# A change to a kernel

A Trainium2 kernel in raw Bass. Each change is traced through the code before it is run; then its result is given, and at the end why.

## The inputs

From the reference program:

~~~python
D_MODEL = 1024
BATCH = 1
SEQ = 512
DEPTH = 2
N_A_LAYERS = DEPTH // 2
N_B_LAYERS = DEPTH - N_A_LAYERS
SSM_EXPAND = 2
D_INNER = SSM_EXPAND * D_MODEL
SSM_HEAD_DIM = 64
SSM_HEADS = D_INNER // SSM_HEAD_DIM
SSM_GROUPS = 4
SSM_STATE = 128
CONV_WIDTH = 4
CHUNK = 256
CONV_DIM = D_INNER + 2 * SSM_GROUPS * SSM_STATE
SSM_IN_DIM = D_INNER + CONV_DIM + SSM_HEADS
MLA_HEADS = 16
QK_NOPE = 64
QK_ROPE = 32
V_HEAD = 64
Q_LORA = 384
KV_LORA = 256
ROPE_BASE = 10000.0
Q_BLOCK = 128
MLA_IN_DIM = Q_LORA + MLA_HEADS * V_HEAD
EPS = 1e-6
DEPTH_2 = 1
GRID_W = 64
CTX_LEN = 256
HEAD_DIM = 128
N_Q_HEADS = 8
N_KV_HEADS = 2
Q_PER_KV = N_Q_HEADS // N_KV_HEADS
ROPE_THETA = 10000.0
GLA_HEADS = 4
GLA_DK = D_MODEL // (2 * GLA_HEADS)
GLA_DV = D_MODEL // GLA_HEADS
GLA_GATE_RANK = 16
GLA_GATE_NORM = 16.0
GLA_CHUNK = 64
D_FF = 4 * D_MODEL
N_CTX_GROUPS = 6
D_IN = int(sum(IN_SIZES))
IN_OFFSETS = tuple(int(o) for o in np.cumsum(IN_SIZES)[:-1])
_drawn_inputs = setup_inputs
def setup_inputs(seed=0):
    out = dict(first_inputs(seed))
    for name, value in second_inputs(seed + 1).items():
        if name != "x":
            out[name + "_2"] = value
    return out
def setup_inputs(seed=0):
    import zlib
    import numpy as np
    out = dict(_drawn_inputs(seed))
    spreads = {}
    factors = {'g_pre': 4.94,
     'ssm_conv_b': 5.26,
     'ssm_g_out': 7.669,
     'kv_g_in': 8.0,
     'kv_g_latent': 8.0,
     'mla_g_q': 8.0,
     'g_final': 5.455,
     'ctx_2': 3.895,
     'c_ctx_2': 3.172,
     'norm1_2': 8.0,
     'q_norm_2': 8.0,
     'k_norm_2': 8.0,
     'w_gk_fwd_2': 5.293,
     'b_gk_fwd_2': 27.152,
     'w_gk_bwd_2': 4.656,
     'b_gk_bwd_2': 24.318,
     'gla_norm_2': 26.761,
     'norm2_2': 17.282,
     'ssm_D': 3.173}
    for name, (base, spread) in spreads.items():
        noise = np.random.default_rng([zlib.crc32(name.encode()), seed]).standard_normal(out[name].shape)
        drawn = base * np.exp(spread * noise) if base else spread * noise
        out[name] = jnp.asarray(drawn.astype(out[name].dtype))
    for name, factor in factors.items():
        out[name] = (out[name] * factor).astype(out[name].dtype)
    return out
~~~

## The kernel

This version passes the check below. Parts that the changes do not touch are left out, as marked.

~~~python
import numpy as np
import concourse.bass as bass
from concourse import mybir
from concourse.alu_op_type import AluOpType as ALU
from contextlib import ExitStack, contextmanager
F32 = mybir.dt.float32
F32R = mybir.dt.float32r
BF16 = mybir.dt.bfloat16
I32 = mybir.dt.int32
U8 = mybir.dt.uint8
ACT = mybir.ActivationFunctionType
AX = mybir.AxisListType
P = 128
T = 512
TT = T // P
D = 1024
DC = D // P
# ... lines 18 to 30 left out
MH = 16
# ... lines 32 to 34 left out
QLC, KVC = QL // P, KVL // P
QUAD = 4
CTX = 256
TA = T + CTX
HD = 128
KVH, QH, QPK = 2, 8, 4
# ... lines 41 to 46 left out
q_unit = lambda j: j + 2 * KVH if j else KVH
# ... lines 48 to 73 left out
ADA_W = 4
# ... lines 75 to 81 left out
def _gla_fills():
    main = lambda h, d: [(("d", h, d), 0)]
    side = lambda h, d: [(("d", h, d), 1)]
# ... lines 85 to 104 left out
GLA_UNITS = [job for job, part in GLA_PIECES if part == 0 and job[0] != "d"]
def _gla_uses():
    uses, n = {}, [0, 0]
    for job, part in GLA_PIECES:
        kind, h, c = job
# ... lines 110 to 144 left out
SLOT = max(max(sizes) for _, _, _, sizes in UNITS.values())
# ... lines 146 to 161 left out
class Steps:
    def __init__(self, eng, sem):
        self.eng, self.sem, self.n, self.base = eng, sem, 0, 0
# ... lines 165 to 167 left out
    def wait(self):
        self.eng.wait_ge(self.sem, self.base + self.n)
# ... lines 170 to 175 left out
def _build(nc, ins, out):
    KB = 1024
    ctx = ExitStack()
    with ctx:
# ... lines 180 to 182 left out
        def at(name, shape, dtype, offset):
            size = int(np.prod(shape[1:])) * mybir.dt.size(dtype)
            assert offset + size <= SLAB, (name, offset + size)
            return nc.alloc_sbuf_tensor_at(name, shape, dtype, offset=base + offset)
# ... lines 187 to 195 left out
        sems, dve_steps, act_steps = {}, [], []
        def sem(name):
            if name not in sems:
                sems[name] = ctx.enter_context(nc.semaphore(name))
            return sems[name]
# ... lines 201 to 203 left out
        ah = fixed("ah", [P, DC, T], F32R)
        al = fixed("al", [P, DC, T], F32R)
# ... lines 206 to 215 left out
        wh = fixed("wh", [P, 2, SLOT], F32R)
        wl = fixed("wl", [P, 2, SLOT], F32R)
# ... lines 218 to 222 left out
        norm_v_at = fixed.at
# ... lines 224 to 247 left out
        ps = ctx.enter_context(nc.psum_tensor("ps", [P, 8, T], F32))
        def bank(n, parts=slice(0, P), cols=slice(0, T)):
            return ps[parts, n, cols]
        ARENA, ARENA_END = 155 * KB, 208 * KB
        rows_at = fixed.at
        after = Region(ARENA_END, SLAB)
# ... lines 254 to 258 left out
        rot = r("rot", [P, 2, T])
        q_rot = r("q_rot", [P, T])
        raw_loaded = [sem("raw_loaded0"), sem("raw_loaded1")]
        hi_ready, lo_ready, unit_done = sem("hi_ready"), sem("lo_ready"), sem("unit_done")
        acc_free = [sem("acc_free0"), sem("acc_free1")]
# ... lines 264 to 270 left out
        CREDIT = 2
# ... lines 272 to 282 left out
        ACC0 = {}
# ... lines 284 to 289 left out
        def unit(stage, i, n):
            first, per, _, _ = UNITS[stage]
            return first + i * per + n
        def slot(stage, n):
            first, per, trips, _ = UNITS[stage]
            assert trips == 1 or per % 2 == 0
            return (first + n) % 2
# ... lines 297 to 325 left out
        def unit_source(stage, i, n):
# ... lines 327 to 364 left out
            if stage == "gla":
                kind, h, c = GLA_UNITS[n]
# ... lines 367 to 374 left out
        def flat(tensor, s, size, k=None):
            v = tensor[:, s, 0:size]
            return v if k is None else v.rearrange("p (k m) -> p k m", k=k)
# ... lines 378 to 387 left out
        cum_saved = nc.dram_tensor("cum_saved", (NH, T), F32, kind="Internal").ap()
# ... lines 389 to 431 left out
        turn, red, red2 = (r2(name, [P, T]) for name in ("turn", "red", "red2"))
# ... lines 433 to 435 left out
        gates = r("gates", [P, DC, T])
# ... lines 437 to 453 left out
        def load_unit(sp, stage, i, n):
            s, size = slot(stage, n), UNITS[stage][3][n]
            src = unit_source(stage, i, n)
# ... lines 457 to 459 left out
        def load_ada(act, m):
# ... lines 461 to 466 left out
            src = ada[:, 2 * pair:2 * pair + 2, block * (ADA_W * P):(block + 1) * (ADA_W * P)]
# ... lines 468 to 531 left out
        def accumulate(dst, w_hi, w_lo, x_hi, x_lo, before=None, ks=None, low=None):
# ... lines 533 to 542 left out
        def project(dst, stage, n, x_hi, x_lo, k, m, cols=None, before=None, ks=None, low=None):
# ... lines 544 to 562 left out
        def norm_pe_summed(pe, name, src, b=NORM_BANK):
# ... lines 564 to 568 left out
        def square_chunk(act, name, src, s, gain=None):
# ... lines 570 to 587 left out
        def norm_squares(act, name, src, n=T, after=None, before=None, count=None):
# ... lines 589 to 611 left out
        def norm_act(act, name, src, width, n=T, after=None, b=NORM_BANK, eps=EPS, dst=rstd[:]):
# ... lines 613 to 615 left out
        def norm_high(act, name, dst, shift=None, n=T, at_=0, count=None):
# ... lines 617 to 624 left out
        def norm_dve(dve, name, src, gain, hi, lo, shift=None, n=T, at_=0, count=None):
# ... lines 626 to 679 left out
            pe.wait_ge(sem("dve_steps"), 2)
# ... lines 681 to 865 left out
        def act_mamba(act):
# ... lines 867 to 909 left out
            def gate(stage, i, g, c):
                if g:
                    act.wait_ge(sem("gated"), (g - 1) * 4 + c + 1)
                act.wait_ge(unit_done, unit(stage, i, 6 + c) + 1 + CREDIT)
                nc.scalar.activation(zs[:, c], bank(c % 2), ACT.Silu).then_inc(acc_free[c % 2], 1)
            def load_rows_of(pair):
# ... lines 916 to 919 left out
                src = cum_saved[2 * pair:2 * pair + 2].rearrange("(a h) t -> a h t", a=1).broadcast_to([P, 2, T])
# ... lines 921 to 957 left out
            def scale(g):
                act.wait_ge(sem("gsq_used"), g + 1 + AHEAD)
                nc.scalar.activation(norm_ln[:], bank(4), ACT.Ln, bias=EPS, scale=4.0 / DI).then_inc(sem("grstd"), 1)
                act.wait_ge(sem("grstd"), g * 2 + 1)
                nc.scalar.activation(bank(4), norm_ln[:], ACT.Exp, scale=-0.5).then_inc(sem("grstd"), 1)
# ... lines 963 to 1036 left out
            act.wait_ge(sem("turned"), 2)
# ... lines 1038 to 1050 left out
            st = Steps(dve, sem("dve_steps"))
# ... lines 1052 to 1075 left out
        def dve_mamba(dve):
# ... lines 1077 to 1139 left out
                    nc.vector.tensor_scalar(o[:], o[:], PI_IN, -PI_IN, ALU.min, ALU.max).then_inc(sem("turned"), 1)
# ... lines 1141 to 1153 left out
            def modulate(m):
# ... lines 1155 to 1160 left out
                for k in range(2):
                    if k:
                        st.wait()
# ... lines 1164 to 1173 left out
            def take_modulation(phase):
# ... lines 1175 to 1178 left out
                nc.vector.tensor_tensor(mod[:, phase * n:(phase + 1) * n], sums, bias, ALU.add).then_inc(sem("mod_taken"), 1)
# ... lines 1180 to 1204 left out
            def heads(g):
# ... lines 1206 to 1208 left out
                def take_y(pair):
                    dve.wait_ge(sem("y_ready"), g * 4 + pair + 1 + AHEAD)
                    nc.vector.scalar_tensor_tensor(xs[:, pair], xs[:, pair], dcol[:, g * 4 + pair:g * 4 + pair + 1], bank(6 + pair % 2),
                                                   ALU.mult, ALU.add).then_inc(sem("y_taken"), 1)
# ... lines 1213 to 1234 left out
            def sum_squares(g, parts):
                for p in parts:
# ... lines 1237 to 1239 left out
                    nc.vector.tensor_tensor(norm_sq[:, 0], norm_sq[:, 0], norm_sq[:, 1] if p == 1 else norm_v[:, p - 2],
                                            ALU.add).then_inc(sem("gsq_summed"), 1)
# ... lines 1242 to 1261 left out
            def output(stage, i, n0, w, halves=(0, 1)):
                for c in halves:
                    dve.wait_ge(*((unit_done, unit(stage, i, n0 + w) + 1 + CREDIT) if c else
                                  (sem("half_done"), 4 * (i if stage == "ssm" else GROUPS - 1) + w + 1)))
                    nc.vector.tensor_tensor(resid[:, 2 * w + c], resid[:, 2 * w + c], bank(c), ALU.add).then_inc(acc_free[c], 1)
# ... lines 1267 to 1311 left out
            def last_of_group(c):
                dve.wait_ge(*((unit_done, unit("ssm", GROUPS - 2, 13) + 1 + CREDIT) if c else (sem("half_done"), 4 * (GROUPS - 1))))
                nc.vector.tensor_tensor(resid[:, 6 + c], resid[:, 6 + c], bank(c), ALU.add).then_inc(acc_free[c], 1)
# ... lines 1315 to 1318 left out
            st.wait()
            st(nc.vector.tensor_tensor(gain1_final[:], gain1[:, :, 0], V(V_GFIN, DC), ALU.mult))
            st.wait()
# ... lines 1322 to 1332 left out
        HALVES = list(range(16, 32)) + list(range(16))
        QUADS = MH // QUAD
# ... lines 1335 to 1337 left out
        def pe_mla(pe):
# ... lines 1339 to 1377 left out
            def project_q(u, piece, ks=range(QLC)):
                s, m = slot("mla_q", u), QLC * QUAD * NOPE
                part, cols = (slice(m, m + QLC * P), slice(0, P)) if piece == 0 else (slice(0, m), slice((piece - 1) * P, piece * P))
                vh, vl = (w[:, s, part].rearrange("p (k n) -> p k n", k=QLC) for w in (wh, wl))
                if piece == 0:
                    unit_ready(pe, "mla_q", 0, u)
                b = piece % 2
                if ks[0] == 0:
                    pe.wait_ge(acc_free[b], ACC0["mla_q"][b] + (u if b else 2 * u + piece // 2) + 1)
                ins_ = accumulate(bank(b), [vh[:, k, cols] for k in range(QLC)], [vl[:, k, cols] for k in range(QLC)],
                           [bh[:, KVC + k] for k in range(QLC)], [bl[:, KVC + k] for k in range(QLC)],
                           before=norm_chunk(pe, "cq") if u == 0 and piece == 0 else None, ks=ks)
                if ks[-1] == QLC - 1:
                    ins_.then_inc(sem("q_projected") if piece < 2 else unit_done, 1)
            def scores(h):
                u, j = divmod(h, QUAD)
                pe.wait_ge(sem("k_roped"), 2 * u + 2)
                pe.wait_ge(sem("k_taken"), h + 1)
                pe.wait_ge(sem("q_taken"), h + 1)
                pe.wait_ge(sem("q_roped"), h + 1)
                if h == 0:
                    pe.wait_ge(sem("padded"), 2)
                for t in range(TT):
                    if h and t:
                        pe.wait_ge(sem("exp_done"), (h - 1) * TT + t + 1)
                    elif h:
                        pe.wait_ge(sem("exp_done"), (h - 1) * TT + 2)
                    b, at_ = SCORE_AT[t]
                    nc.tensor.matmul(bank(b)[:, at_:at_ + SEEN[t]], query(h, slice(0, P))[:, t * P:(t + 1) * P],
                                     keys[h % 2][:, h // 2, 0:SEEN[t]], start=True, stop=False)
                    ins_ = nc.tensor.matmul(bank(b)[:, at_ + t * P:at_ + SEEN[t]], ident_b[:], earlier_b[:], start=False, stop=True)
                    if t:
                        ins_.then_inc(sem("scores_ready"), 1)
            def turn_probs(h, part):
                tiles = TURNS[part]
                pe.wait_ge(sem("probs_ready"), h * TT + tiles[-1] + 1)
                if part < 2 and h == 0:
                    pe.wait_ge(sem("v_taken"), 2 * QUADS - 1 + part)
                elif part == 2:
                    pe.wait_ge(sem("probs_copied"), h * 3 + 1)
                else:
                    pe.wait_ge(sem("probs_copied"), h * 3 - part)
                n = 0
                for t in tiles:
                    for k in range(t + 1):
                        a = SEEN_AT[t] + k * P
                        ins_ = nc.tensor.transpose(bank(6 + part % 2)[:, n * P:(n + 1) * P], probs[:, h % 2, a:a + P], ident[:])
                        n += 1
                ins_.then_inc(sem("probs_turned"), 1)
            def outputs(pair):
# ... lines 1428 to 1435 left out
                ins_.then_inc(sem("o_ready"), 1)
            out_lows = {}
            def out_pieces(pieces):
                for n, ks in pieces:
                    if n not in out_lows:
                        out_lows[n] = unit_high(pe, "mla_out", 0, n)
                        pe.wait_ge(acc_free[n], ACC0["mla_out"][n] + 1)
                    for k in ks:
                        pe.wait_ge(sem("o_low"), k + 1)
# ... lines 1445 to 1450 stand in the diff
            project_q(0, 1)
# ... lines 1452 to 1460 stand in the diff
                    for piece, ks in Q_PARTS[h % QUAD]:
                        project_q(h // QUAD + 1, piece, ks)
                out_pieces(OUT_EARLY.get(h, ()))
                if h % 2 == 0 and h:
# ... lines 1465 to 1473 stand in the diff
                    pe.wait_ge(acc_free[n], i + (ACC0["mla_out"][n] + 1))
                    project(bank(n), "mla_out", n, chunk(ah), chunk(al), DC, P, low=low).then_inc(unit_done, 1)
        SCORE_AT = ((2, 0), (2, P), (3, 0), (4, 0))
# ... lines 1477 to 1483 stand in the diff
            def next_split(n):
                act.wait_ge(unit_done, unit("mla_in", 0, n) + 1 + CREDIT)
                split_ahead(act, "mla_in", 0, n)
# ... lines 1487 to 1520 left out
            def take_q(u, piece):
                act.wait_ge(*((sem("q_projected"), 2 * u + piece + 1) if piece < 2 else (unit_done, unit("mla_q", 0, u) + 1 + CREDIT)))
                if piece == 0:
                    if u:
                        act.wait_ge(sem("q_roped"), QUAD * u)
                    nc.scalar.activation(q_rot[:], bank(0), ACT.Copy, scale=MLA_SCALE).then_inc(acc_free[0], 1)
# ... lines 1527 to 1543 left out
            def copy_turned(h, part):
                act.wait_ge(sem("probs_turned"), h * 3 + part + 1)
                if part == 0 and h > 1:
                    act.wait_ge(sem("o_ready"), h // 2)
# ... lines 1548 to 1553 left out
            def gate_high(pair):
                act.wait_ge(sem("o_taken"), pair + 1)
                nc.scalar.activation(ah[:, pair], norm_v[:, 0], ACT.Copy).then_inc(sem("o_high"), 1)
            for u in range(QUADS):
                take_k(u)
                act.wait_ge(unit_done, unit("mla_kv", 0, u) + 1 + CREDIT)
# ... lines 1560 to 1565 left out
            for h in range(MH):
# ... lines 1567 to 1571 left out
                if h + 1 < MH:
                    exp(h + 1, 2)
                    exp(h + 1, 3)
                taken = Q_TAKEN[h % QUAD] if h // QUAD + 1 < QUADS else None
                if taken in (0, 1):
                    take_q(h // QUAD + 1, taken)
                copy_turned(h, 0)
                copy_turned(h, 1)
                if taken == 2:
                    take_q(h // QUAD + 1, taken)
# ... lines 1582 to 1588 stand in the diff
                    act.wait_ge(acc_free[n], i + (ACC0["mla_out"][n] + 2))
                    square_chunk(act, "final", col(resid, i * 2 + n), 0, vec[:, bass.ds(i * 2 + n + V_GFIN, 1)])
            done(act, 3)
        def head_tables(dve):
            st = dve_steps[0]
            st(nc.vector.stream_shuffle(gain_swap[:], vec[:, V_QN:V_QN + 2], HALVES))
            st.wait()
            for kind, (c, scale) in enumerate(((V_QN, HD ** -0.5), (V_KN, 1.0))):
                nc.vector.tensor_scalar(head_cs[:, kind, 0], axcos[:], V(c), scale, ALU.mult, ALU.mult)
                nc.vector.tensor_scalar(head_cs[:, kind, 1], axsin[:], gain_swap[:, kind:kind + 1], scale, ALU.mult,
                                        ALU.mult).then_inc(sem("head_tables"), 1)
        def dve_mla(dve):
            dve.sem_inc(norm_v_ready, 2 * DC)
            def take_in(n):
# ... lines 1603 to 1605 left out
                dve.wait_ge(unit_done, unit("mla_in", 0, n) + 1 + CREDIT)
# ... lines 1607 to 1610 left out
            sin, cos = rope_cs[:, 1], rope_cs[:, 0]
            def sum_ctx():
                first, acc = NORM_AT["ctx"][1], norm_v[:, 2, 0:CTX]
                for j in range(first, first + DC):
                    dve.wait_ge(norm_sq_ready, j + 1)
                    if j > first:
                        dve.wait_ge(norm_sq_used, j)
                        nc.vector.tensor_tensor(acc, acc, norm_sq[:, j % 2, 0:CTX], ALU.add).then_inc(norm_sq_used, 1)
# ... lines 1619 to 1622 left out
            def turn_pairs(src, R):
                st(nc.vector.stream_shuffle(rot[R, 1], src, HALVES))
                st(nc.vector.tensor_tensor(rot[R, 0], src, cos[R], ALU.mult))
                st.wait()
                st(nc.vector.tensor_tensor(rot[R, 1], rot[R, 1], sin[R], ALU.mult))
                st.wait()
# ... lines 1629 to 1659 left out
            def take_v(u):
                for two in range(2):
                    dve.wait_ge(*((sem("v_projected"), u + 1) if two == 0 else (unit_done, unit("mla_kv", 0, u) + 1 + CREDIT)))
                    nc.vector.tensor_copy(vals[:, 2 * two:2 * two + 2, u * QUAD * VH:(u + 1) * QUAD * VH],
# ... lines 1664 to 1672 stand in the diff
                    dve.wait_ge(sem("scores_ready"), 3 * (h + 1 - RING))
                nc.vector.tensor_tensor(query(h, ROPE_AT), rot[R, 0], rot[R, 1], ALU.add).then_inc(sem("q_roped"), 1)
            def top(h, t):
                b, at_ = SCORE_AT[t]
# ... lines 1677 to 1679 left out
            def divide(h, tiles):
# ... lines 1681 to 1683 left out
                st.wait()
# ... lines 1685 to 1689 left out
                    top(h, t)
            def gate(pair):
                dve.wait_ge(sem("o_ready"), pair + 1)
                if pair:
# ... lines 1694 to 1699 stand in the diff
                nc.vector.tensor_tensor(al[:, pair], norm_v[:, 0], ah[:, pair].bitcast(F32), ALU.subtract).then_inc(sem("o_low"), 1)
            for u in range(QUADS):
                spread_k(u)
                take_v(u)
# ... lines 1704 to 1706 left out
            turn_q(0)
            rope_q(0, 0)
            rope_q(0, 1)
            tops(0)
            rope_q(0, 2)
            rope_q(0, 3)
            divide(0, (0, 1))
            divide(0, (2, 3))
            for h in range(MH):
# ... lines 1716 to 1736 stand in the diff
                for n in range(2):
                    dve.wait_ge(unit_done, unit("mla_out", i, n) + 1 + CREDIT)
                    o = resid[:, bass.ds(i * 2 + n, 1)].rearrange("p a n -> p (a n)")
                    nc.vector.tensor_tensor(o, o, bank(n), ALU.add).then_inc(acc_free[n], 1)
# ... lines 1741 to 1743 left out
        def act_between(act):
            norm_act(act, "norm1", None, D, b=GAINED_BANK, eps=EPS * EPS)
            norm_high(act, "norm1", chunk(ah), lambda j: mod[:, j, 0:1])
            norm_act(act, "final", None, D, b=FINAL_BANK, dst=norm_sq[:, 1])
        def dve_between(dve):
            dve.wait_ge(sem("chunk_summed"), SUMMED_AT["final"] + DC + 1)
            nc.vector.scalar_tensor_tensor(norm_v[:, 2], norm_v[:, 1], EPS, norm_v[:, 2], ALU.mult, ALU.add).then_inc(sem("chunk_summed"), 1)
# ... lines 1751 to 1766 left out
        p_rstd = r("p_rstd", [P, TA])
        p_cos = r("p_cos", [P, T])
        p_sin = r("p_sin", [P, T])
        q_hi, q_lo = r("q_hi", [P, 2, T], F32R), at("q_lo", [P, 2, T], F32R, gos_at)
        k_hi, k_lo = (at(f"k_{n}", [P, KVH, TA], F32R, ARENA_END + k * KVH * TA * 4) for k, n in enumerate(("hi", "lo")))
        probs_at = r.at
        g_probs = r("g_probs", [P, 2, TA])
        probs_t_at = r.at
        g_probs_t = r("g_probs_t", [P, 2, KT, P])
        head_cs = r("head_cs", [P, 2, 2, T])
        g_nmax = r("g_nmax", [P, 2])
        g_rsum = r("g_rsum", [P, 2])
# ... lines 1779 to 1785 stand in the diff
        gla_at = r.at
        branch_gate = r("branch_gate", [P, T])
        branch_prod = r("branch_prod", [P, T])
        merged_hi, merged_lo = at("merged_hi", [P, DC, T], F32R, r.at), at("merged_lo", [P, DC, T], F32R, merged_at)
# ... lines 1790 to 1794 left out
        QK_ALL = T + TA
# ... lines 1796 to 1810 left out
        before, before_c, total, total_e = [], [], [], []
# ... lines 1812 to 1819 left out
        MID_BANKS = ((2, 3), (4, 5), (2, 3), (4, 5), (2, 3), (6, 7), (2, 3))
# ... lines 1821 to 1862 left out
        PROJECT = {1: range(0, 2), 2: range(2, 5), 3: range(5, DC)}
        GATE_AHEAD = {NQ - 7 + k: range(k, k + 1 + k // 6) for k in range(7)}
        score_bank = lambda n: 2 + 2 * (n % 2)
        K_BANKS = ((2, 1), (4, 5))
        k_cos = (k_feat[:, 0, 0:T], k_feat[:, 1, 0:T])
        q_at, k_at = (lambda j: j + KVH + 1 if j else 1), (lambda n: n + 2)
        split_q_at, split_k_at = (lambda j: j + (1, 2, 3)[min(j, 2)]), (lambda n: 2 * n + 2)
        def pe_gqa(pe):
# ... lines 1871 to 1873 left out
            def project_k(n):
                main, side = K_BANKS[n]
                if n == 0:
                    pe.wait_ge(acc_free[1], ACC0["gqa"][1] + 1)
# ... lines 1878 to 1880 left out
                project(bank(main), "gqa", K_UNIT + n, chunk(ah), chunk(al), DC, P, low=low).then_inc(sem("k_projected"), 1)
                project_ctx("gqa", K_UNIT + n, bank(side)[:, 0:CTX], P).then_inc(unit_done, 1)
            def sum_k(n):
# ... lines 1884 to 1886 left out
                nc.tensor.matmul(bank(7)[:, 0:CTX], ones[:], k_sq[n][:, T:TA], start=True, stop=True).then_inc(sem("k_sums"), 1)
# ... lines 1888 to 1905 left out
            def project_q(j, ks):
                if ks[0] == 0:
                    lows[KVH + j] = unit_high(pe, "gqa", 0, q_unit(j))
                    pe.wait_ge(acc_free[0], ACC0["gqa"][0] + 2 * j + 1)
                ins_ = project(bank(0), "gqa", q_unit(j), chunk(ah), chunk(al), DC, P, ks=ks, low=lows[KVH + j])
                if ks[-1] == DC - 1:
                    ins_.then_inc(unit_done, 1)
            def branch_gate_ahead(ks):
                if ks[0] == 0:
                    unit_ready(pe, "branch_a", 0, 0)
                    pe.wait_ge(acc_free[0], ACC0["branch_a"][0] + 1)
                ins_ = project(bank(0), "branch_a", 0, chunk(ah), chunk(al), DC, P, ks=ks)
                if ks[-1] == DC - 1:
# ... lines 1919 to 1924 stand in the diff
                b = score_bank(n)
                if n == 0:
                    pe.wait_ge(sem("gv_taken"), 3)
                if n == 0:
                    pe.wait_ge(sem("qk_low"), split_k_at(0))
                elif t == 0:
                    pe.wait_ge(sem("qk_low"), split_q_at(j))
                if n >= 2:
                    pe.wait_ge(sem("g_exp"), n - 1)
                tile = slice(t * P, (t + 1) * P)
                terms = ((q_hi, k_hi), (q_hi, k_lo), (q_lo, k_hi))
                for cols, dst in ((slice(0, T), bank(b)), (slice(T, TA), bank(b + 1)[:, 0:CTX])):
                    for k, (q, keys_) in enumerate(terms):
                        ins_ = nc.tensor.matmul(dst, q[:, j % 2, tile], keys_[:, j // QPK, cols], start=k == 0, stop=k == 2)
                ins_.then_inc(sem("g_scores"), 1)
            def turn_probs(n):
                pe.wait_ge(sem("g_probs_ready"), n + 1)
                pe.wait_ge(*((sem("g_copied"), n) if n else (sem("k_ln"), KVH)))
                for k in range(KT):
                    ins_ = nc.tensor.transpose(bank(6 + k // 4)[:, k % 4 * P:(k % 4 + 1) * P], g_probs[:, n % 2, k * P:(k + 1) * P], ident[:])
                ins_.then_inc(sem("g_turned"), 1)
            def outputs(n):
                j, t = divmod(n, TT)
                pe.wait_ge(sem("g_copied"), n + 1)
                if t == 0:
                    pe.wait_ge(acc_free[1], ACC0["gqa"][1] + 1 + j + 1)
# ... lines 1951 to 1969 left out
            project_q(0, range(DC))
            project_k(0)
            sum_q(0)
            project_k(1)
            sum_k(0)
            project_q(1, range(0, DC // 2))
# ... lines 1976 to 1988 stand in the diff
                turn_probs(n)
                if n:
                    outputs(n - 1)
            outputs(NQ - 1)
        def act_gqa(act):
            def take_k(n):
                main, side = K_BANKS[n]
                act.wait_ge(sem("k_projected"), MH // 2 + n + 1)
                nc.scalar.activation(k_sq[n][:, 0:T], bank(main), ACT.Square).then_inc(sem("k_squared"), 1)
                act.wait_ge(unit_done, unit("gqa", 0, K_UNIT + n) + 1 + CREDIT)
                nc.scalar.activation(k_sq[n][:, T:TA], bank(side)[:, 0:CTX], ACT.Square).then_inc(sem("k_squared"), 1)
# ... lines 2000 to 2002 left out
            def scale_k(n):
                act.wait_ge(sem("k_sums"), n + 1)
                nc.scalar.activation(k_rstd[n][:], ps[:, 6:8].rearrange("p b n -> p (b n)")[:, 0:TA], ACT.Ln, bias=EPS,
                                     scale=1.0 / HD).then_inc(sem("k_ln"), 1)
                act.wait_ge(sem("k_ln"), n + 1)
                nc.scalar.activation(k_rstd[n][:], k_rstd[n][:], ACT.Exp, scale=-0.5).then_inc(sem("qk_rstd"), 1)
            def take_q(j):
                act.wait_ge(unit_done, unit("gqa", 0, q_unit(j)) + 1 + CREDIT)
                if j:
                    act.wait_ge(sem("q_sums"), j)
                nc.scalar.activation(p_sq[:, 0:T], bank(0), ACT.Square).then_inc(sem("q_squared"), 1)
            def scale_q(j):
                act.wait_ge(sem("q_sums"), j + 1)
# ... lines 2016 to 2021 stand in the diff
                act.wait_ge(sem("qk_ready"), k_at(n))
                nc.scalar.activation(k_hi[:, n], k_feat[:, n], ACT.Copy).then_inc(sem("qk_high"), 1)
            def high_q(j):
# ... lines 2025 to 2059 left out
            nc.scalar.activation(lr_s[QUARTER[0], T:TA], bank(1, slice(0, 32), slice(0, CTX)), ACT.Copy).then_inc(sem("decay_high"), 1)
            act.wait_ge(unit_done, unit("lr", 0, 0) + 1 + CREDIT)
            nc.scalar.activation(lr_s[QUARTER[0], 0:T], bank(0, slice(0, 32)), ACT.Copy).then_inc(sem("decay_high"), 1)
            split_ahead(act, "lr", 0, 0)
            for half in range(2):
                act.wait_ge(unit_done, unit("gqa", 0, half) + 1 + CREDIT)
                split_ahead(act, "gqa", 0, half)
            take_q(0)
            split_ahead(act, "gqa", 0, q_unit(0))
            take_k(0)
            scale_q(0)
            take_k(1)
            high_q(0)
            scale_k(0)
# ... lines 2074 to 2079 stand in the diff
                if t == 1 and j:
# ... lines 2081 to 2087 stand in the diff
                copy_turned(n)
                if n == TT:
                    high_k(1)
                if t == 1 and j + 1 < QH:
                    high_q(j + 1)
                if t == 2 and j + 1 < QH:
                    split_ahead(act, "gqa", 0, q_unit(j + 1))
                if t == 3:
                    stack_high(j)
            split_ahead(act, "branch_a", 0, 0)
            high(QH - 1)
# ... lines 2099 to 2119 stand in the diff
                st.wait()
                nc.vector.tensor_tensor(k_feat[:, n, 0:T], k_cos[n], k_rstd[n][:, 0:T], ALU.mult)
                nc.vector.tensor_tensor(k_feat[:, n, T:TA], k_feat[:, n, T:TA], k_rstd[n][:, T:TA], ALU.mult).then_inc(sem("qk_ready"), 1)
            def low_k(n):
                dve.wait_ge(sem("qk_high"), split_k_at(n))
                nc.vector.tensor_tensor(k_lo[:, n], k_feat[:, n], k_hi[:, n].bitcast(F32), ALU.subtract).then_inc(sem("qk_low"), 1)
            def low_q(j):
# ... lines 2127 to 2133 stand in the diff
                turn(bank(0), 0, p_cos[:], acc_free[0])
            def turned_q(j):
                turned(0, p_cos[:], acc_free[0], ACC0["gqa"][0] + 2 * j + 2)
            def scale_q(j):
                dve.wait_ge(sem("qk_rstd"), q_at(j))
                st.wait()
                nc.vector.tensor_tensor(p_cos[:], p_cos[:], p_rstd[:, 0:T], ALU.mult).then_inc(sem("qk_ready"), 1)
            def take_v(part):
                dve.wait_ge(*((sem("gv_projected"), part + 1) if part < 2 else (unit_done, unit("gqa", 0, 1) + 1 + CREDIT)))
# ... lines 2143 to 2149 left out
            def scale(n):
                dve.wait_ge(sem("g_exp"), n + 1)
                st(nc.vector.reciprocal(g_rinv[:, n % 2:n % 2 + 1], g_rsum[:, n % 2:n % 2 + 1]))
                st.wait()
                nc.vector.tensor_scalar(g_probs[:, n % 2], g_probs[:, n % 2], g_rinv[:, n % 2:n % 2 + 1], None,
                                        ALU.mult).then_inc(sem("g_probs_ready"), 1)
# ... lines 2156 to 2158 left out
            def lr_low(k, b, cols, src):
                dve.wait_ge(sem("decay_high"), k + 1)
                nc.vector.tensor_tensor(lr_s[QUARTER[2], cols], src, lr_s[QUARTER[0], cols].bitcast(F32), ALU.subtract).then_inc(acc_free[b], 1)
# ... lines 2162 to 2165 left out
            lr_low(0, 1, slice(T, TA), bank(1, slice(0, 32), slice(0, CTX)))
# ... lines 2167 to 2169 left out
            turn_q(0)
            turned_q(0)
            scale_q(0)
            turn_k(0)
            turned_k(0)
            low_q(0)
# ... lines 2176 to 2198 stand in the diff
                    scale_q(j + 1)
                if t == 3 and j + 2 < QH:
                    turn_q(j + 2)
                if t == 3 and j < QH // 2:
                    gained(dve, 2 * j)
                    gained(dve, 2 * j + 1)
                elif t == 3 and j < QH // 2 + 2:
                    stack_low(j - QH // 2)
            low(QH - 1)
# ... lines 2208 to 2212 left out
        def pe_branch(pe, name):
# ... lines 2214 to 2222 left out
            for i in range(DC):
                for n in range(2):
# ... lines 2225 to 2228 left out
                    if name == "branch_a" and i == 0:
                        head_low = lambda k: pe.wait_ge(acc_free[1], ACC0["gqa"][1] + 2 + k + 1)
# ... lines 2231 to 2233 left out
                    if name == "branch_g" and i == 0 and n == 0:
# ... lines 2235 to 2237 left out
                        project(bank(0), name, 0, chunk(ah), chunk(al), DC, P, ks=range(DC // 2, DC)).then_inc(unit_done, 1)
# ... lines 2239 to 2249 left out
        def act_branch(act, name):
# ... lines 2251 to 2257 left out
            for i in range(DC):
                act.wait_ge(unit_done, i * 2 + (unit(name, 0, 0) + 1 + CREDIT))
# ... lines 2260 to 2265 left out
                act.wait_ge(unit_done, i * 2 + (unit(name, 0, 1) + 1 + CREDIT))
# ... lines 2267 to 2276 left out
        def dve_branch(dve, name, first):
# ... lines 2278 to 2283 left out
            def modulate_late(m):
# ... lines 2285 to 2292 left out
                for k in range(LATE_KS):
                    w, scale = ada_late[m % 3][:, k], c_act[:, half * LATE_KS + k, 0:1]
                    if k:
                        st.wait()
# ... lines 2297 to 2303 left out
            for i in range(DC):
                dve.wait_ge(unit_done, i * 2 + (unit(name, 0, 1) + 1 + CREDIT))
# ... lines 2306 to 2317 left out
                else:
                    nc.vector.tensor_tensor(merged[:, i], merged[:, i], branch_prod[:], ALU.add).then_inc(taken, 1)
# ... lines 2320 to 2323 left out
            if first:
# ... lines 2325 to 2327 left out
                st.wait()
# ... lines 2329 to 2347 left out
        def pe_gla(pe):
            lows = {}
            def piece(job, part):
                kind, h, c = job
# ... lines 2352 to 2367 left out
                if part:
                    ins_.then_inc(sem("gla_main") if kind in "kv" else unit_done, 1)
# ... lines 2370 to 2454 left out
        def act_gla(act):
            st = act_steps[0]
            mains = [job for job in GLA_UNITS if job[0] in "kv"]
            def evacuate(job, part):
                kind, h, c = job
# ... lines 2460 to 2470 left out
                if kind in "kv":
# ... lines 2472 to 2475 left out
                    elif part == 2:
                        act.wait_ge(unit_done, unit("gla", 0, n) + 1 + CREDIT)
                        nc.scalar.activation(dst[:, off + T:off + TA], bank(1)[:, 0:CTX], ACT.Copy).then_inc(acc_free[1], 1)
                        split_ahead(act, "gla", 0, n)
                elif part == 1:
                    act.wait_ge(unit_done, unit("gla", 0, n) + 1 + CREDIT)
# ... lines 2482 to 2824 left out
        def act_end(act):
# ... lines 2826 to 2833 left out
            def load_quarter(i, q):
# ... lines 2835 to 2839 left out
                src = mlp2[:, bass.ds(i, 1), k0:k0 + DC // 2, cols].rearrange("p a k n -> p (a k) n")
# ... lines 2841 to 2892 left out
        def dve_end(dve):
# ... lines 2894 to 2961 left out
            def take(i, r, t):
                tile, cols = quarter_of(r, t)
                dst, src = acc[:, tile, cols], bank(MID_BANKS[r][t])
# ... lines 2965 to 3071 left out
            sp.wait_ge(sem("dve_steps"), 1)
# ... lines 3073 to 3181 left out
~~~

## The check

Each version is built for the chip and then run in the instruction-level simulator with its race detector on. The run must end, and the outputs must be finite and agree with the reference within bounds. A version can fail by a data race, a semaphore race, a deadlock, NaN or inf, wrong values, a read of memory that it has not written, or a refusal by the build. The simulator fills memory that was never written with NaN and refuses most reads of bytes that still belong to an earlier tile.

## Change 1, to the kernel above

~~~diff
--- before.py
+++ after.py
@@ -1445,6 +1445,16 @@
                         ins_ = project(bank(n), "mla_out", n, chunk(ah), chunk(al), DC, P, ks=[k], low=out_lows[n])
                         if k == DC - 1:
                             ins_.then_inc(unit_done, 1)
+            def last_pieces(k):
+                weights = lambda w, n: flat(w, slot("mla_out", n), DC * P, DC)[:, k]
+                pe.wait_ge(sem("o_high"), k + 1)
+                for n in range(2):
+                    nc.tensor.matmul(bank(n), weights(wh, n), ah[:, k], start=False, stop=False)
+                    out_lows[n](k, P)
+                    nc.tensor.matmul(bank(n), weights(wl, n), ah[:, k], start=False, stop=False)
+                pe.wait_ge(sem("o_low"), k + 1)
+                for n in range(2):
+                    nc.tensor.matmul(bank(n), weights(wh, n), al[:, k], start=False, stop=True).then_inc(unit_done, 1)
             for u in range(QUADS):
                 project_kv(u)
             project_q(0, 0)
@@ -1452,9 +1462,8 @@
             stay_busy(2, 9)
             scores(0)
             project_q(0, 2)
-            for h in range(MH):
-                if h + 1 < MH:
-                    scores(h + 1)
+            for h in range(MH - 1):
+                scores(h + 1)
                 if h:
                     turn_probs(h - 1, 2)
                 if h // QUAD + 1 < QUADS:
@@ -1465,9 +1474,17 @@
                     outputs(h // 2 - 1)
                 turn_probs(h, 0)
                 turn_probs(h, 1)
+            out_pieces(((1, (3,)),))
+            turn_probs(MH - 2, 2)
+            out_pieces(((1, (4,)),))
+            turn_probs(MH - 1, 0)
+            turn_probs(MH - 1, 1)
+            out_pieces(((0, (5,)),))
             turn_probs(MH - 1, 2)
+            out_pieces(((1, (5,)),))
             outputs(MH // 2 - 1)
-            out_pieces(((0, (5, 6)), (1, (5, 6)), (0, (7,)), (1, (7,))))
+            out_pieces(((0, (6,)), (1, (6,))))
+            last_pieces(DC - 1)
             with pe.Fori(1, UNITS["mla_out"][2]) as i:
                 for n in range(2):
                     low = unit_high(pe, "mla_out", i, n)
@@ -1477,7 +1494,7 @@
         TURNS = ((0, 1), (2,), (3,))
         Q_PARTS = (((0, (0, 1, 2)),), ((1, (0, 1)),), ((1, (2,)), (2, (0,))), ((2, (1, 2)),))
         Q_TAKEN = (0, None, 1, 2)
-        OUT_EARLY = {12: ((0, (0, 1, 2)),), 13: ((0, (3, 4)),), 14: ((1, (0, 1, 2)),), 15: ((1, (3, 4)),)}
+        OUT_EARLY = {12: ((0, (0, 1, 2)),), 13: ((0, (3, 4)),), 14: ((1, (0, 1, 2)),)}
         def act_mla(act):
             def in_taken(n):
                 act.wait_ge(acc_free[n % 2], ACC0["mla_in"][n % 2] + n // 2 + 2)
@@ -1582,7 +1599,6 @@
                 if h % 2 and h > 2:
                     gate_high(h // 2 - 1)
             copy_turned(MH - 1, 2)
-            gate_high(MH // 2 - 1)
             with trips(act, UNITS["mla_out"][2]) as i:
                 for n in range(2):
                     split_ahead(act, "mla_out", i, n)
@@ -1664,9 +1680,16 @@
                                           bank(6 + two).rearrange("p (t d) -> p t d", t=2)).then_inc(sem("v_taken"), 1)
             def turn_q(u):
                 dve.wait_ge(acc_free[0], ACC0["mla_q"][0] + 2 * u + 2)
-                if u:
-                    dve.wait_ge(sem("q_roped"), QUAD * u)
                 turn_pairs(q_rot[:], slice(0, P))
+            def turn_q_begin(u):
+                dve.wait_ge(acc_free[0], ACC0["mla_q"][0] + 2 * u + 2)
+                dve.wait_ge(sem("q_roped"), QUAD * u)
+                st(nc.vector.stream_shuffle(rot[:, 1], q_rot[:], HALVES))
+                st(nc.vector.tensor_tensor(rot[:, 0], q_rot[:], cos[:], ALU.mult))
+            def turn_q_end():
+                st.wait()
+                st(nc.vector.tensor_tensor(rot[:, 1], rot[:, 1], sin[:], ALU.mult))
+                st.wait()
             def rope_q(u, j):
                 h, R = QUAD * u + j, slice(j * ROPE, (j + 1) * ROPE)
                 if h >= RING:
@@ -1694,6 +1717,10 @@
                     dve.wait_ge(sem("o_high"), pair)
                     dve.wait_ge(sem("o_low"), pair)
                 nc.vector.tensor_tensor(norm_v[:, 0], bank(5), gates[:, pair], ALU.mult).then_inc(sem("o_taken"), 1)
+            def gate_both(pair):
+                dve.wait_ge(sem("o_ready"), pair + 1)
+                nc.vector.tensor_tensor(ah[:, pair], bank(5), gates[:, pair], ALU.mult).then_inc(sem("o_high"), 1)
+                gate(pair)
             def gate_low(pair):
                 dve.wait_ge(sem("o_taken"), pair + 1)
                 dve.wait_ge(sem("o_high"), pair + 1)
@@ -1716,21 +1743,24 @@
                 u, j = h // QUAD + 1, h % QUAD
                 if h + 1 < MH:
                     tops(h + 1)
-                if u < QUADS and 0 < j < 3:
-                    rope_q(u, 2 * j - 2)
-                    rope_q(u, 2 * j - 1)
+                if u < QUADS and j == 1:
+                    turn_q_begin(u)
+                elif u < QUADS and j > 1:
+                    rope_q(u, 2 * j - 4)
+                    rope_q(u, 2 * j - 3)
                 if h + 1 < MH:
                     divide(h + 1, (0, 1))
+                if u < QUADS and j == 1:
+                    turn_q_end()
+                if h + 1 < MH:
                     divide(h + 1, (2, 3))
                 if h % 2 == 0 and h > 2:
                     gate_low(h // 2 - 2)
                 if h % 2 == 0 and h:
                     gate(h // 2 - 1)
-                if u < QUADS and j == 0:
-                    turn_q(u)
             gate_low(MH // 2 - 2)
             sums_clear(dve, "final", 2)
-            gate(MH // 2 - 1)
+            gate_both(MH // 2 - 1)
             gate_low(MH // 2 - 1)
             head_tables(dve)
             with trips(dve, UNITS["mla_out"][2]) as i:
@@ -1779,7 +1809,8 @@
         g_rinv = r("g_rinv", [P, 2])
         gain_swap = r("gain_swap", [P, 2])
         k_sq = [at(f"k_sq{n}", [P, TA], F32, a) for n, a in enumerate((probs_t_at, probs_at))]
-        k_rstd = [at(f"k_rstd{n}", [P, TA], F32, a + TA * 4) for n, a in enumerate((probs_t_at, probs_at))]
+        k_rstd = [at(f"k_rstd{n}", [P, TA], F32, a) for n, a in enumerate((probs_t_at + TA * 4, norm_v_at))]
+        k_sin = at("k_sin", [P, T], F32, norm_v_at + TA * 4)
         r = Region(second_at, ARENA_END)
         merged_at = r.at
         merged = r("merged", [P, DC, T])
@@ -1919,6 +1950,7 @@
                     ins_.then_inc(unit_done, 1)
             def sum_q(j):
                 pe.wait_ge(acc_free[0], ACC0["gqa"][0] + 2 * j + 2)
+                pe.wait_ge(sem("q_squared"), j + 1)
                 nc.tensor.matmul(bank(0), ones[:], p_sq[:, 0:T], start=True, stop=True).then_inc(sem("q_sums"), 1)
             def scores(n):
                 j, t = divmod(n, TT)
@@ -1976,13 +2008,16 @@
             sum_k(1)
             project_q(1, range(DC // 2, DC))
             scores(0)
+            sum_q(1)
             for n in range(NQ):
                 j, t = divmod(n, TT)
                 if n + 1 < NQ:
                     scores(n + 1)
-                if t == 0 and j + 1 < QH:
+                if t == 0 and 0 < j < QH - 1:
                     sum_q(j + 1)
-                if t in PROJECT and j + 2 < QH:
+                if n == 0:
+                    project_q(2, PROJECT[1])
+                elif n > 1 and t in PROJECT and j + 2 < QH:
                     project_q(j + 2, PROJECT[t])
                 elif n in GATE_AHEAD:
                     branch_gate_ahead(GATE_AHEAD[n])
@@ -2016,6 +2051,9 @@
                 if j:
                     act.wait_ge(sem("qk_ready"), q_at(j - 1))
                 nc.scalar.activation(p_rstd[:, 0:T], bank(0), ACT.Ln, bias=EPS, scale=1.0 / HD).then_inc(acc_free[0], 1)
+                if j != 1:
+                    root_q(j)
+            def root_q(j):
                 act.wait_ge(acc_free[0], ACC0["gqa"][0] + 2 * j + 3)
                 nc.scalar.activation(p_rstd[:, 0:T], p_rstd[:, 0:T], ACT.Exp, scale=-0.5).then_inc(sem("qk_rstd"), 1)
             def high_k(n):
@@ -2074,6 +2112,7 @@
             high_k(0)
             scale_k(1)
             take_q(1)
+            scale_q(1)
             exp(0)
             for n in range(NQ):
                 j, t = divmod(n, TT)
@@ -2081,7 +2120,9 @@
                     high(j - 1)
                 if n + 1 < NQ:
                     exp(n + 1)
-                if t == 0 and j + 1 < QH:
+                if n == 0:
+                    root_q(1)
+                elif t == 0 and j + 1 < QH:
                     scale_q(j + 1)
                 if t == 3 and j + 2 < QH:
                     take_q(j + 2)
@@ -2099,21 +2140,21 @@
             done(act, 4)
         def dve_gqa(dve):
             st = dve_steps[0]
-            def turn(src, kind, dst, release):
-                st(nc.vector.stream_shuffle(p_sin[:], src, HALVES))
+            def turn(src, kind, dst, release, side=p_sin):
+                st(nc.vector.stream_shuffle(side[:], src, HALVES))
                 nc.vector.tensor_tensor(dst, src, head_cs[:, kind, 0], ALU.mult).then_inc(release, 1)
-            def turned(kind, dst, *released):
+            def turned(kind, dst, *released, side=p_sin):
                 st.wait()
-                st(nc.vector.tensor_tensor(p_sin[:], p_sin[:], head_cs[:, kind, 1], ALU.mult))
+                st(nc.vector.tensor_tensor(side[:], side[:], head_cs[:, kind, 1], ALU.mult))
                 st.wait()
                 dve.wait_ge(*released)
-                st(nc.vector.tensor_tensor(dst, dst, p_sin[:], ALU.add))
+                st(nc.vector.tensor_tensor(dst, dst, side[:], ALU.add))
             def turn_k(n):
                 dve.wait_ge(sem("k_squared"), 2 * n + 1)
                 st.wait()
-                turn(bank(K_BANKS[n][0]), 1, k_cos[n], sem("k_read"))
+                turn(bank(K_BANKS[n][0]), 1, k_cos[n], sem("k_read"), (p_sin, k_sin)[n])
             def turned_k(n):
-                turned(1, k_cos[n], sem("k_read"), n + 1)
+                turned(1, k_cos[n], sem("k_read"), n + 1, side=(p_sin, k_sin)[n])
             def scale_k(n):
                 dve.wait_ge(sem("qk_rstd"), k_at(n))
                 dve.wait_ge(*((sem("k_ctx"), 1) if n else (acc_free[1], ACC0["gqa"][1] + 2)))
@@ -2127,7 +2168,7 @@
                 dve.wait_ge(sem("qk_high"), split_q_at(j))
                 nc.vector.tensor_tensor(q_lo[:, j % 2], p_cos[:], q_hi[:, j % 2].bitcast(F32), ALU.subtract).then_inc(sem("qk_low"), 1)
             def turn_q(j):
-                dve.wait_ge(sem("q_squared"), j + 1)
+                dve.wait_ge(unit_done, unit("gqa", 0, q_unit(j)) + 1 + CREDIT)
                 if j:
                     dve.wait_ge(sem("qk_low"), split_q_at(j - 1))
                 st.wait()
@@ -2176,23 +2217,25 @@
             scale_k(0)
             turn_k(1)
             low_k(0)
-            turned_k(1)
+            turn_q(1)
             top(0)
-            turn_q(1)
-            scale_k(1)
-            scale(0)
             for n in range(NQ):
                 j, t = divmod(n, TT)
                 if t == 1 and j:
                     low(j - 1)
                 if n + 1 < NQ:
                     top(n + 1)
+                if n == 0:
+                    scale(0)
                 if t == 2 and j + 1 < QH:
                     low_q(j + 1)
                 if n + 1 < NQ:
                     scale(n + 1)
                 if t == 0 and j + 1 < QH:
                     turned_q(j + 1)
+                if n == 0:
+                    turned_k(1)
+                    scale_k(1)
                 if n == TT + 1:
                     low_k(1)
                 if t == 1 and j + 1 < QH:
~~~

### Trace

1. The diff, hunk by hunk.
- `last_pieces` on PE: banks 0 and 1, `ah`/`al` chunk 7, `o_high`, `o_low`, `unit_done`.
- MLA PE loop: `range(MH - 1)`, an explicit tail, shorter `OUT_EARLY`.
- ACT loses `gate_high(7)`.
- DVE: `turn_q` is split into begin and end (`rot`, `q_rot`); `gate_both(7)` writes `ah[:, 7]`; `rope_q` moves to j = 2, 3.
- GQA memory: `k_rstd[1]` moves to `norm_v_at`; new `k_sin` sits behind it.
- GQA PE: `sum_q` gains a `q_squared` wait; `sum_q(1)` and the start of `project_q(2)` move earlier.
- GQA ACT: `scale_q(1)` is split, with `root_q(1)` later.
- GQA DVE: `side=` operand; `turn_q` waits `unit_done` instead of `q_squared`; `turned_k(1)`, `scale_k(1)` and `scale(0)` move into trip n = 0.

2. Are all pieces of mla_out still issued once, in accumulation order? Bank 0: chunks 0-2 (h=12), 3-4 (h=13), 5, 6, then 7. Bank 1: 0-2 (h=14), 3, 4, 5, 6, then 7. `last_pieces` issues hi·hi, the wl product, then hi·lo with `stop=True` and `unit_done`, n=0 before n=1. The count stays two, in unit order. `out_lows[n]` exists from the first piece; its body is left out, as is the proof that `(k, P)` is its signature.

3. Can the new PE tail deadlock? `out_pieces(((0, (5,)),))` stands before `turn_probs(MH - 1, 2)` and needs `o_low` 6. That is `gate_low(5)`, DVE trip h=14, needing `o_high` 6 from ACT `gate_high(5)` at h=13 and `o_taken` 6 from DVE h=12. The DVE work ahead of it at h=14 is `divide(15, ...)`, fed by `scores(15)`, which PE issued in its last loop trip. Nothing in that chain needs a later PE step. Chunk 6 needs `o_low` 7: `gate_low(6)` after the DVE loop, on ACT `gate_high(6)` at h=15, which follows `copy_turned(15, 1)`; PE has issued its transposes. Chunk 7 follows `outputs(7)`, which gives `o_ready` 8. No cycle.

4. `o_high` now has two incrementers. Can DVE's increment meet a wait meant for ACT's? DVE runs `gate_low(6)` first, which waits `o_high` at 7, so all seven ACT increments have landed before `gate_both` makes 8. PE's wait for 8 can be met only by DVE. `gate(7)` then waits `o_high` 7 and `o_low` 7, which protects `norm_v[:, 0]` against the readers of pair 6. `gate_low(7)` waits `o_taken` 8 and `o_high` 8 before reading `norm_v[:, 0]` and `ah[:, 7]`. The semaphores also cover DVE's own read-after-write, which the Trainium skill's VectorE page says program order does not.

5. Is the DVE write of `ah[:, 7]` safe and legal? Inputs are PSUM bank 5 and SBUF `gates`: one PSUM tensor input, SBUF output in F32R, the same kind of write as `al`. Older PE reads of `ah` precede `outputs(7)` on PE, and `o_ready` 8 is awaited; matmuls complete in program order. Removing ACT's `gate_high(7)` takes no other wait ACT relied on for the next weights, because it preceded completion of unit 0 even before the change.

6. MLA queries. For u=1: begin at h=1, end before `divide(2, (2, 3))`, ropes 0,1 at h=2 and 2,3 at h=3. `scores(4)` is issued at PE h=3 and needs `q_roped` 5; the ropes at DVE h=2 give 6 before DVE asks for `tops(4)`. `scores(6)` needs 7; h=3 gives 8. For u=3 the same shift applies: begin at h=9, ropes at h=10 and 11, `scores(12)` at PE h=11. Rewriting `rot` at begin(u) waits `q_roped` 4u, after the final ropes of u-1. ACT overwrites `q_rot` only after `q_roped` 4u, which implies the earlier turn has finished. `st.wait()` covers shuffle to multiply and multiply to rope.

7. Memory in GQA. `k_rstd[1]` takes 768·4 = 3072 bytes at `norm_v_at`, and `k_sin` bytes 3072 to 5120. `norm_v` reaches at least 3·2048 = 6144, since index 2 is used. Do older users remain? The first norm's values feed the `ah`/`al` projected by PE, and `k_sums` and `k_squared` follow such projections, so those reads are past. ACT writes all of `k_rstd[1]` before DVE's `qk_rstd` 3 is met; DVE writes all of `k_sin` by shuffle before `turned_k(1)`. `gained` starts at n=3, after `scale_k(1)` at n=0; its body is left out. The old address lay in `g_probs[:, 1]`, which exp(1) writes; the move avoids that overlap.

8. Counts. `qk_rstd`: q0=1, k0=2, k1=3, `root_q(1)`=4, and `q_at(1)` = 1+2+1 = 4. `qk_ready`: q0=1, k0=2, k1=3 at n=0, q1=4 at n=1. `qk_low` keeps q0=1, k0=2, q1=3, k1=4, q2=5. `acc_free[0]` above ACC0: `turn_q(1)` makes 4, the Ln makes 5, and `project_q(2)` awaits 2·2+1 = 5. All agree.

9. First GQA trips. DVE: `turn_q(1)`, `top(0)`, `top(1)`, `scale(0)`, `scale(1)`, `turned_q(1)`, `turned_k(1)`, `scale_k(1)`. PE: `scores(0)`, `sum_q(1)`, `scores(1)`, `project_q(2)`, `turn_probs(0)`. ACT: `take_q(1)`, `scale_q(1)`, `exp(0)`, `exp(1)`, `root_q(1)`. `sum_q(1)` needs only the second q turn and square; DVE issues the turn before it needs scores. `project_q(2)` needs the Ln, which stands ahead of `exp(0)`. No ring forms. Trip n=1 skips projection through `n > 1`, and n=2, 3 finish chunks 2 to 7. `k_sin` keeps k1 apart from q1, which uses `p_sin`.

10. `turn_q` drops `q_squared`. Is `p_sq` or bank 0 now overwritten early? `sum_q` waits both the DVE release and the new `q_squared`, so the matmul into bank 0 follows both reads and reads finished squares. What remains is ACT's Square and DVE's turn reading bank 0 at the same time. The Trainium skill's PSUM page says two engines reading one bank and quadrant together raise a collision. Both are reads, so no value depends on order; whether the check's race detector reports read against read is not shown. The passing `SCORE_AT` places tiles 0 and 1 in bank 2 with per-tile `top` and `exp`, which points to such reads overlapping already, though the `top` and `exp` waits are left out.

11. No missing write, cycle or count fault follows from the printed lines. The riskiest new access is the simultaneous bank 0 read; the overwrite behind it is closed by `pe.wait_ge(sem("q_squared"), j + 1)`. The forecast is a pass, with a bank conflict as the main alternative.

Verdict before the run: it passes the check (chance of passing: 66 in 100).

### Result

The version failed with a data race.

~~~text
PsumBankConflict: PSUM bank conflict (core 0): DVE READ(ps) and the earlier Activation READ(ps) both use PSUM bank 0, partitions 0-31, and nothing orders them: the earlier instruction is Activation instruction #821 and engine DVE is only synchronized with Activation instructions through #819.
Prior Instruction I-12305 : ACT Activation wait:S[unit_done]>=93 out=[dt.float32@p_sq_152_set:[[768, 128], [1, 512]]] in=[dt.float32@ps_set:[[4096, 128], [1, 512]], 0, 1, 0] func=ActivationFunctionType.Square  update:S[q_squared]++1
Current Instruction I-15635 : DVE StreamShuffle wait:S[dve_steps]>=188 out=[dt.float32@p_sin_155_set:[[512, 128], [1, 512]]] in=[dt.float32@ps_set:[[4096, 128], [1, 512]]] mask=(16, 17, 18, 19, 20, 21, 22, 23, 24, 25, 26, 27, 28, 29, 30, 31, 0, 1, 2, 3, 4, 5, 6, 7, 8, 9, 10, 11, 12, 13, 14, 15)  update:S[dve_steps]++1
~~~

## Trying a fix

Step 10 found this fault: ACT instruction #821 is `take_q`'s Square of bank 0, while DVE's StreamShuffle in `turn_q` is synchronized only through #819. `unit_done` orders both reads after PE, not against each other. DVE must wait for `q_squared` at j + 1.

~~~diff
--- before.py
+++ after.py
@@ -2169,5 +2169,5 @@
                 nc.vector.tensor_tensor(q_lo[:, j % 2], p_cos[:], q_hi[:, j % 2].bitcast(F32), ALU.subtract).then_inc(sem("qk_low"), 1)
             def turn_q(j):
-                dve.wait_ge(unit_done, unit("gqa", 0, q_unit(j)) + 1 + CREDIT)
+                dve.wait_ge(sem("q_squared"), j + 1)
                 if j:
                     dve.wait_ge(sem("qk_low"), split_q_at(j - 1))
~~~

The Square's own increment now orders DVE's shuffle and multiply behind it, and through ACT behind the projection. No count moves. ACT's `take_q(1)` stands before `exp(0)` and needs only `q_sums` 1 and the projection, so DVE's earlier `turn_q(1)` closes no ring. The remaining risk is a second fault behind the first: the reuse of `norm_v_at`, whose other users are partly left out, or a late `scale_k(1)`. Chance of passing: 85 in 100.

The patched version passed the check.

The run confirms that the one-line patch cures the fault; the patched version was not run on a chip. It gives up the overlap of the two bank 0 reads, and `turn_q`'s part of the change. The `q_squared` wait left in `sum_q` is now redundant. The forecast's "needs only `q_sums` 1 and the projection" covers the waits inside `take_q(1)` alone. On ACT, `high_k(0)` and `scale_k(1)` stand first, waiting on `qk_ready` 2 and `k_sums` 2. DVE's `scale_k(0)`, which gives the first, stands before `turn_q(1)`, and PE's `sum_k(1)`, which gives the second, stands before `sum_q(1)`, so these waits need nothing from `turn_q(1)` either.

## Why change 1 failed

The rule is in the Trainium skill's PSUM page: two engines on one bank and quadrant at once raise `PSUM_COLLISION`, reads against reads included. Before the change, `dve.wait_ge(sem("q_squared"), j + 1)` kept DVE's reads behind the Square.

A chip would be harmed when the reads overlap: the page measured ScalarE-read with VectorE-read colliding on 20 of 20 executes, with mostly wrong data. This kernel on a chip was not run.

The trace in hindsight. Step 10 went wrong. It found the pair, then wrote "Both are reads, so no value depends on order". The PSUM page it cited says the opposite: colliding readers mostly get wrong data. The check also counts a PSUM bank conflict as a data race, so "whether the check's race detector reports read against read is not shown" was no ground for closing.

The step then leaned on `SCORE_AT` to suggest that such overlaps already pass, while admitting that the waits of `top` and `exp` were not visible; that inference supported nothing.

The change's wait in `turn_q` has the same unit and count as ACT's in `take_q`, a sign visible in the printed lines that both engines are released together.

Step 11 named the simultaneous read as the riskiest access but still forecast a pass. The `q_squared` wait it cites in `sum_q` does close the overwrite on ACT's side, since it orders PE after the Square, but it does not order the two reads against each other. The counts in step 8 hold, and the patched version leaves them as they were.

To carry over. When a wait between a ScalarE and a VectorE read of one PSUM bank and quadrant is replaced by a wait on their common producer, check that something still orders the two reads: the PSUM page forbids read against read too.
